# A change to a kernel

A Trainium2 kernel in raw Bass. Each change is traced through the code before it is run; then its result is given, and at the end why.

## The inputs

From the reference program:

~~~python
D_MODEL = 1024
BATCH = 1
SEQ = 256
DEPTH = 1
DEC_BATCH = 8
DEC_SEQ = 1
PAST_LEN = 2048
PAGE_SIZE = 128
SSD_HEADS = 16
SSD_HEADDIM = 64
SSD_D = SSD_HEADS * SSD_HEADDIM
SSD_GROUPS = 2
D_STATE = 128
CONV_W = 4
CONV_DIM = SSD_D + 2 * SSD_GROUPS * D_STATE
SSD_CHUNK = 64
HG_HEADS = 8
HG_DK = 128
HG_DV = 128
HG_D = HG_HEADS * HG_DV
HG_CHUNK = 32
D_MIX = SSD_D + HG_D
IN_SPLITS = (SSD_D, CONV_DIM, SSD_HEADS, HG_HEADS * HG_DK, HG_HEADS * HG_DK, HG_D, HG_D)
IN_COLS = sum(IN_SPLITS)
N_EGROUPS = 4
EXPERTS_PER_GROUP = 4
N_EXPERTS = N_EGROUPS * EXPERTS_PER_GROUP
EXPERT_FF = 512
TOP_K = 2
PLE_DIM = 256
EPS = 1e-6
kernel_name = 'hybrid_ssd_hgrn2_hmoe_decode_step'
~~~

The reference program's inputs, by name, type and shape:

~~~text
x_prompt: float32 [1, 256, 1024]
x_sample: float32 [8, 1, 1024]
state_ssm: float32 [1, 8, 16, 64, 128]
state_conv: float32 [1, 8, 3, 1536]
state_hgrn: float32 [1, 8, 8, 128, 128]
p_prompt: float32 [1, 1, 256, 256]
p_sample: float32 [1, 8, 1, 256]
norm_mix_w: float32 [1, 1024]
w_in: float32 [1, 1024, 6672]
conv_w: float32 [1, 4, 1536]
conv_b: float32 [1, 1536]
dt_bias: float32 [1, 16]
a_log: float32 [1, 16]
d_skip: float32 [1, 16]
ssd_norm_w: float32 [1, 1024]
lb_logits: float32 [2, 1024]
hg_norm_w: float32 [1, 1024]
w_out: float32 [1, 2048, 1024]
norm_ffn_w: float32 [1, 1024]
w_router_group: float32 [1, 1024, 4]
b_router_group: float32 [1, 4]
w_router_expert: float32 [1, 1024, 16]
b_router_expert: float32 [1, 4, 4]
w_exp_gate: float32 [1, 16, 1024, 512]
w_exp_up: float32 [1, 16, 1024, 512]
w_exp_down: float32 [1, 16, 512, 1024]
norm_ple_w: float32 [1, 1024]
w_ple_gate: float32 [1, 1024, 1024]
w_ple_proj: float32 [1, 256, 1024]
final_norm_w: float32 [1024]
~~~

## The kernel

This version passes the check below. Parts that the changes do not touch are left out, as marked.

~~~python
from contextlib import ExitStack
import concourse.bass as bass
import numpy as np
from concourse import mybir
ALU = mybir.AluOpType
ACT = mybir.ActivationFunctionType
AX = mybir.AxisListType
F32 = mybir.dt.float32
P = 128
D = 1024
NP_, NS = 256, 8
T = NP_ + NS
KT = D // P
H, HD, N = 16, 64, 128
G = 2
# ... lines 16 to 18 left out
HH, DK, DV = 8, 128, 128
E, EG, EPG, FF = 16, 4, 4, 512
# ... lines 21 to 24 left out
ARENA = 43400
# ... lines 26 to 28 left out
P_X, P_Q, P_F, P_V, P_Z, P_G = 0, 12, 20, 28, 36, 44
NPROJ = 52
# ... lines 31 to 33 left out
K_IOTA = K_W4 + 4
K_TOK = K_IOTA + 384
K_EPS = K_TOK + 3
K_N = K_EPS + 1
R_CW, R_CB, R_SN, R_HN, R_MIX, R_FFN, R_PLE, R_FIN, R_LB = 0, 48, 60, 68, 76, 84, 92, 100, 108
# ... lines 39 to 59 left out
        self.at = {}
    def add(self, *name):
        self.at[name] = len(self.at)
    def __getitem__(self, name):
        return self.at[name if isinstance(name, tuple) else (name,)]
class ExpertSems:
    def __init__(self, sem, k):
        def pair(name):
# ... lines 68 to 74 left out
        self.rows, self.sent = pair("rows"), pair("sent")
def make_jobs():
    a, v = JobList(), JobList()
    for ft in range(KT):
# ... lines 79 to 86 left out
    for tt in range(2):
# ... lines 88 to 91 left out
    for g in range(G):
# ... lines 93 to 97 left out
    for n in range(P_F - 4, P_V + 4):
        a.add("proj", n)
# ... lines 100 to 103 left out
    for i in range(2):
        a.add("st", i)
    for n in range(P_V + 4, P_V + 8):
        a.add("proj", n)
    for tt in range(2):
# ... lines 109 to 112 left out
    for h in range(HH):
        for tt in range(2):
            for b in range(2):
                v.add("lv", h, tt, b)
        v.add("off", h)
        if h:
            v.add("os", h - 1)
# ... lines 120 to 130 stand in the diff
    for c in range(KT):
        v.add("mix", c)
    a.add("norm", 1)
    v.add("rt")
    for tt in range(3):
# ... lines 136 to 139 left out
    for ft in range(KT):
        v.add("yt", ft)
# ... lines 142 to 148 left out
    for tt in range(3):
# ... lines 150 to 152 left out
def build(nc, ins, outs, consts):
    ja, jv = make_jobs()
    ds = bass.ds
    def dram(name, shape):
        return nc.dram_tensor(name, shape, F32, kind="Internal").ap()
    bc_rows = dram("bc_rows", (NS, 2 * G * N))
    v_rows = dram("v_rows", (NS, HH * DV))
# ... lines 160 to 166 left out
    with ctx:
        def sb(name, shape):
            return ctx.enter_context(nc.sbuf_tensor(name, shape, F32))
        def sem(name):
            return ctx.enter_context(nc.semaphore(name))
        K = sb("K", [P, K_N])
# ... lines 173 to 180 left out
        arena = sb("arena", [P, ARENA])
        used = [0]
        def carve(*shape, at=None):
            if at is not None:
                used[0] = at
            n = int(np.prod(shape))
            v = arena[:, used[0]:used[0] + n]
            used[0] += n
            assert used[0] <= ARENA, used[0]
            if len(shape) == 1:
                return v
            names = "abcd"[:len(shape)]
            return v.rearrange(f"p ({' '.join(names)}) -> p {' '.join(names)}",
                               **{c: s for c, s in zip(names, shape)})
        PR = carve(NPROJ, T)
        W = carve(2, 4096)
        smalls = carve(900)
        early = used[0]
        CV = carve(CT, T)
        vtok = carve(2, D)
        temp = used[0]
        slot0 = early + 2 * KT * T
        xdt = carve(2, D)
        xw = carve(2, D)
        btok = carve(2, G * N)
        CBm = carve(G, 384)
# ... lines 207 to 216 stand in the diff
        drow = carve(P)
        crow = carve(CONV)
        convu = carve(CT, NS, 3)
        assert used[0] <= decode
        AM = carve(2, H, P, at=P_Z * T)
        rows_a = vtok[:, :, :].rearrange("p a b -> p (a b)")
        tail, bcs = rows_a[:, 0:CONV], rows_a[0:NS, CONV:CONV + 2 * G * N]
# ... lines 224 to 230 stand in the diff
        klt = carve(2, 2, P)
        assert used[0] <= decode
        KL = [carve(2, NP_, at=KT * T), carve(2, NP_)]
        assert used[0] <= P_Q * T
        stage_h = carve(HH, DV, at=early)
        vb = carve(2, HH * DV)
        assert used[0] <= early + CT * T
        vss = stage_h[0:NS, :, :].rearrange("p a b -> p (a b)")
        KK = sq
        ysq, osq, ms = PR[:, P_Z:P_Z + 8], PR[:, P_V:P_V + 8], PR[:, P_Q:P_Q + 8]
        htok = carve(3, D, at=early)
        EW = [carve(3, 4096, at=slot0), carve(3, 4096, at=0)]
        xg = carve(2, D)
        xgT = carve(2, KT, P)
        sil = carve(2, FF)
        act = carve(2, FF)
# ... lines 247 to 253 stand in the diff
        slot1 = carve(3, E)
        pairs = carve(3, 2, D, at=0)
        acc = carve(3, D)
        WP = carve(2, 4096, at=slot0)
        wpp = carve(2, D)
        ptok = carve(3, PLE)
        assert used[0] <= slot0 + 12288
        pT = carve(2, T, at=12288)
# ... lines 262 to 264 left out
        def small(*shape):
# ... lines 266 to 268 left out
            assert sm[0] <= 900
# ... lines 270 to 284 left out
        av = small(3, H)
        wdec = small(2, H)
        ea = small(H)
        DX = small(NS, KT)
        EX = small(NS, KT)
        xds = small(NS, KT)
        yss = small(NS, KT)
# ... lines 292 to 303 left out
        row_of = ctx.enter_context(nc.sbuf_tensor("rows", [P, 2, 3 * E], mybir.dt.uint32))
        most = ctx.enter_context(nc.sbuf_tensor("most", [P, 1], mybir.dt.int32))
        dtx = sq[0:NS, 0:4, :].rearrange("p a b -> p (a b)")[:, 0:D]
        eax = sq[0:NS, 4:8, :].rearrange("p a b -> p (a b)")[:, 0:D]
        bank = [ctx.enter_context(nc.psum_tensor(f"bank{i}", [P, 512], F32)) for i in range(8)]
        a_full, a_took = sem("a_full"), sem("a_took")
        v_full, v_took = sem("v_full"), sem("v_took")
# ... lines 311 to 317 stand in the diff
        sq_done, norm_done = sem("sq_done"), sem("norm_done")
        dve, o_dve = sem("dve"), sem("o_dve")
# ... lines 320 to 324 left out
        am_ready = sem("am_ready")
        xw_ready = sem("xw_ready")
# ... lines 327 to 334 stand in the diff
        hg_sig, hg_fk = sem("hg_sig"), sem("hg_fk")
        drow_ready = sem("drow_ready")
        mixers_done = sem("mixers_done")
        lb_exp, lb_in = sem("lb_exp"), sem("lb_in")
        qk_ready, kl_ready = sem("qk_ready"), sem("kl_ready")
        at_ready = sem("at_ready")
        vs_out, vb_in = sem("vs_out"), [sem("vb_in0"), sem("vb_in1")]
# ... lines 342 to 358 left out
        def _(eng):
            eng.dma_start(K[:, :], consts).then_inc(ld_k, 16)
            for i, (t0, n) in enumerate(TOK):
                src = ins["x_prompt"][0, t0:t0 + n] if i < 2 else ins["x_sample"][:, 0]
                eng.dma_start(xtok[0:n, i], src).then_inc(ld_x[i], 16)
            starts = ([C_X + 512 * g for g in range(3)] + [C_Q + 512 * g for g in range(6)] +
                      [C_Z + 512 * g for g in range(2)] + [C_Q + 3 * D + 512 * g for g in range(2)])
            for g, c in enumerate(starts):
                if g >= 2:
                    eng.wait_ge(a_full, ja["proj", 4 * g - 5] + 1)
                eng.dma_start(W[:, g % 2].rearrange("p (k c) -> p k c", k=KT), w_in[:, :, c:c + 512]
                              ).then_inc(w_slot[g % 2], 16)
            def w_out_group(g):
                if g < 2:
                    eng.wait_ge(a_full, ja["proj", 4 * (11 + g) + 3] + 1)
# ... lines 374 to 388 left out
            def ple_weights(done):
                eng.dma_start(ptok[:, 0:2], ins["p_prompt"][0, 0].rearrange("(t p) c -> p t c", p=P)).then_inc(done, 16)
                eng.dma_start(ptok[0:NS, 2], ins["p_sample"][0, :, 0]).then_inc(done, 16)
# ... lines 392 to 396 left out
            eng.wait_ge(a_took, ja["sth", HH - 1] + 1)
# ... lines 398 to 428 left out
            for k in range(TOP_K):
                r = pair_rows[k * T:(k + 1) * T]
                eng.dma_start(pairs[:, 0:2, k], r[0:NP_].rearrange("(t p) d -> p t d", p=P)).then_inc(pair_in, 16)
                eng.dma_start(pairs[0:NS, 2, k], r[NP_:T]).then_inc(pair_in, 16)
            for tt, (t0, n) in enumerate(TOK):
                eng.wait_ge(a_took, ja["out", tt, 1] + 1)
                dst = outs[0][0, t0:t0 + n] if tt < 2 else outs[1][:, 0]
                eng.dma_start(dst, ostage[0:n, tt]).then_inc(o_store, 16)
# ... lines 437 to 451 stand in the diff
            eng.dma_start(dtb, ins["dt_bias"][0:1].to_broadcast([P, H])).then_inc(ld_s, 16)
            eng.dma_start(alog, ins["a_log"][0:1].to_broadcast([P, H])).then_inc(ld_s, 16)
            eng.dma_start(wr[:, :, 0:4], ins["w_router_group"][0].rearrange("(k p) c -> p k c", p=P)).then_inc(ld_r, 16)
            eng.dma_start(wr[:, :, 4:20], ins["w_router_expert"][0].rearrange("(k p) c -> p k c", p=P)).then_inc(ld_r, 16)
            eng.dma_start(rb[:, 0:4], ins["b_router_group"][0:1].to_broadcast([P, 4])).then_inc(ld_r, 16)
            eng.dma_start(rb[:, 4:20], ins["b_router_expert"][0:1].rearrange("o g e -> o (g e)").to_broadcast([P, E])
                          ).then_inc(ld_r, 16)
# ... lines 459 to 473 stand in the diff
            eng.wait_ge(bcs_out, 16)
            for b in range(2):
                bc_load(b)
            eng.wait_ge(a_took, ja["tail", 2] + 1)
            eng.dma_start(outs[3][0, 0], tail[0:3]).then_inc(tail_out, 16)
            eng.dma_start(outs[6][0, :, 2], tail[3:11]).then_inc(tail_out, 16)
            for b in range(NS):
# ... lines 481 to 487 stand in the diff
            def s2_store(b):
                eng.wait_ge(s2_new, HH * (b + 1))
# ... lines 490 to 495 stand in the diff
            eng.dma_start(outs[2][0, 0].rearrange("h p n -> (h p) n").rearrange("(f q) n -> q f n", q=P),
                          stage).then_inc(st_out, 16)
            eng.wait_ge(a_took, ja["vs", 1] + 1)
            eng.dma_start(v_rows, vss).then_inc(vs_out, 16)
            eng.wait_ge(vs_out, 16)
            for b in range(2):
                vb_load(b)
            for b in range(NS):
                s2_store(b)
                if b + 2 < NS:
# ... lines 506 to 509 left out
            eng.wait_ge(a_took, ja["sth", HH - 1] + 1)
            eng.dma_start(outs[4][0, 0].rearrange("h k v -> k h v"), stage_h).then_inc(store, 16)
            n_store += 1
            eng.wait_ge(store, 16 * n_store)
# ... lines 514 to 520 stand in the diff
            for p in range(2):
                eng.memset(xg[:, p], 0.0).then_inc(xg_clear, 1)
            def gather(m, t, base):
# ... lines 524 to 526 left out
                eng.indirect_dma_start(
                    out=xg[:, p], out_offset=None, in_=h_rows,
                    in_offset=bass.IndirectOffsetOnAxis(ap=row_of[:, 0, base + t:base + t + 1], axis=0),
                    bounds_check=T - 1, oob_is_err=False).then_inc(m.rows[p], 16)
# ... lines 531 to 558 left out
        def _(eng):
            mm = nc.tensor.matmul
# ... lines 561 to 563 left out
            def open_a(*name):
                n = ja[name]
# ... lines 566 to 572 left out
            def norm_part(k, c):
                ps = open_a("norm", k) if c == 0 else bank[ja["norm", k] % 4]
                eng.wait_ge(sq_done, k * KT + c + 1)
                last = mm(ps[:, 0:T], ones, sq[:, c], start=(c == 0), stop=(c == KT - 1))
                if c == KT - 1:
                    last.then_inc(a_full, 1)
            eng.wait_ge(ld_k, 16)
            for ft in range(KT):
                ps = open_a("xT", ft)
                for i, (t0, n) in enumerate(TOK):
                    if ft == 0:
# ... lines 584 to 599 stand in the diff
                ps = bank[(n_bank + j) % 4]
                for k in range(KT):
                    last = mm(ps[:, 0:T], w[:, k, j * P:(j + 1) * P], hT[:, k], start=(k == 0), stop=(k == KT - 1))
                last.then_inc(a_full, 1)
            def proj_group(g):
                eng.wait_ge(w_slot[g % 2], 16 * (g // 2 + 1))
                for j in range(4):
                    if g == 0 and j == 0:
                        eng.wait_ge(norm_done, KT)
                    n = ja["proj", 4 * g]
                    proj_tile(g % 2, j, n, n)
# ... lines 611 to 614 left out
            for i, (t0, n) in enumerate(TOK):
                for k in range(KT):
                    last = mm(ps[0:n, H * i:H * i + H], hT[:, k, t0:t0 + n], wdt[:, k], start=(k == 0), stop=(k == KT - 1))
# ... lines 618 to 632 left out
            last.then_inc(a_full, 1)
# ... lines 634 to 644 left out
            after = K[:, K_AFTER:K_AFTER + P]
            mm(ps[:, 0:H], after, av[:, 0], start=True, stop=False)
            mm(ps[:, 0:H], ones, av[:, 1], start=False, stop=True)
            mm(ps[:, H:2 * H], after, av[:, 1], start=True, stop=True).then_inc(a_full, 1)
            for i in range(3):
# ... lines 650 to 652 left out
                last.then_inc(a_full, 1)
# ... lines 654 to 666 left out
            def diff(h):
                ps = open_a("diff", h)
                eng.wait_ge(am_ready, 2)
# ... lines 670 to 673 left out
                mm(ps[:, NP_:384], AM[:, 1, h], causal, start=True, stop=True, skip_group_check=True).then_inc(a_full, 1)
# ... lines 675 to 690 left out
            for i in range(2):
# ... lines 692 to 697 left out
                last.then_inc(a_full, 1)
            proj_group(8)
            eng.wait_ge(a_took, ja["proj", P_V + 7] + 1)
            for tt in range(2):
                for half in range(2):
# ... lines 703 to 706 left out
                    last.then_inc(a_full, 1)
            for half in range(2):
# ... lines 709 to 711 left out
                last.then_inc(a_full, 1)
            def levels(h):
                qk, hl = QK[h // 2 % 2], h % 2
# ... lines 715 to 728 left out
                mm(ps[:, 0:P], qk[:, hl, 7, 0:P], qk[:, hl, 7, P:NP_], start=True, stop=True).then_inc(v_full, 1)
# ... lines 730 to 735 left out
            def head_out(h):
                hl = h % 2
                hc = slice(h * P, (h + 1) * P)
                ps = open_a("klt", h)
                eng.wait_ge(kl_ready, h // 2 + 1)
                for tt in range(2):
                    last = nc.tensor.transpose(ps[:, tt * P:(tt + 1) * P], KL[h // 2 % 2][:, hl, tt * P:(tt + 1) * P], ident)
                last.then_inc(a_full, 1)
                ps = open_a("o", h)
                eng.wait_ge(at_ready, 2 * (h + 1))
                eng.wait_ge(v_took, jv["off", h] + 1)
                mm(ps[:, 0:NP_], vtok[:, 0, hc], AT[:, hl, 0:NP_], start=True, stop=False, skip_group_check=True)
                mm(ps[:, P:NP_], vtok[:, 1, hc], AT[:, hl, NP_:384], start=False, stop=True, skip_group_check=True
                   ).then_inc(a_full, 1)
                ps = open_a("sth", h)
                eng.wait_ge(a_took, ja["klt", h] + 1)
                for tt in range(2):
                    last = mm(ps[:, 0:DV], klt[:, hl, tt], vtok[:, tt, hc], start=(tt == 0), stop=(tt == 1))
                last.then_inc(a_full, 1)
            for h in range(HH):
# ... lines 756 to 758 left out
                if h == Y_NORM_AT:
                    for g in range(G):
                        ps = open_a("yn", g)
                        eng.wait_ge(sq_m, 1)
                        for j in range(4):
                            last = mm(ps[:, 0:T], ones, ysq[:, 4 * g + j], start=(j == 0), stop=(j == 3))
                        last.then_inc(a_full, 1)
                g = 9 + h // 2
# ... lines 767 to 775 stand in the diff
                s = (13 + g) % 2
                if 0 in ks:
# ... lines 778 to 783 left out
                for k in ks:
                    if c == 0 and k >= KT:
                        eng.wait_ge(mixed, k + 1)
                    x = PR[:, k] if k < KT else PR[:, P_F + k - KT]
                    last = mm(ps[:, 0:T], w[:, k, (c % 2) * P:(c % 2) * P + P], x, start=(k == 0), stop=(k == 15))
# ... lines 789 to 792 left out
            for h in range(HH):
                ps = open_a("on", h)
                eng.wait_ge(sq_m, 2 + h // 4)
                mm(ps[:, 0:T], ones, osq[:, h], start=True, stop=True).then_inc(a_full, 1)
            for c in range(4):
                mix(c, range(KT, 16))
            for c in range(4, KT):
                mix(c, range(16))
                norm_part(1, c - 4)
            for c in range(4, KT):
                norm_part(1, c)
# ... lines 804 to 806 left out
            for i, (t0, n) in enumerate(TOK):
                for k in range(KT):
                    last = mm(ps[0:n, 20 * i:20 * i + 20], hT[:, k, t0:t0 + n], wr[:, k], start=(k == 0), stop=(k == KT - 1))
            last.then_inc(v_full, 1)
            for i, (t0, n) in enumerate(TOK):
                for half in range(2):
# ... lines 813 to 815 left out
                    last.then_inc(a_full, 1)
            eng.wait_ge(mt_ready, 3)
            ps = open_v("cnt")
            for i in range(4):
                c = slice(E * i, E * i + E)
                for k in range(min(i + 1, 3)):
                    last = mm(ps[:, c], ones if k < i else K[:, K_CAUSAL:K_CAUSAL + P], Mt[:, k],
                              start=(k == 0), stop=(k == min(i, 2)))
            last.then_inc(v_full, 1)
            def table(ps, turns, ready, used_, done):
# ... lines 826 to 832 stand in the diff
                wg = EW[p][:, 0].rearrange("p (k c) -> p k c", k=KT)
                eng.wait_ge(m.x_took, t * 2 + 2)
# ... lines 835 to 837 left out
                for k in range(KT):
                    last = mm(bank[p][:, :], xgT[:, p, k], wg[:, k], start=(k == 0), stop=(k == KT - 1))
                last.then_inc(m.g_full, 1)
            def turn_rows(m, t, h, p):
                eng.wait_ge(m.rows[p], h * 16 + 16)
# ... lines 843 to 847 left out
            def up(m, t, h, p, wait=True):
# ... lines 849 to 852 left out
                for k in range(KT):
                    last = mm(bank[4 + p][:, :], xgT[:, p, k], wu[:, k], start=(k == 0), stop=(k == KT - 1))
# ... lines 855 to 907 left out
            eng.wait_ge(a_took, ja["ht", 2, 1] + 1)
# ... lines 909 to 926 left out
            for c in range(2):
# ... lines 928 to 930 left out
                last.then_inc(a_full, 1)
            eng.wait_ge(norm_done, 3 * KT)
            for c in range(KT):
                w = WP[:, c // 4].rearrange("p (k c) -> p k c", k=KT)
                ps = open_a("pg", c)
                for k in range(KT):
                    last = mm(ps[:, 0:T], w[:, k, (c % 4) * P:(c % 4 + 1) * P], hT[:, k], start=(k == 0), stop=(k == KT - 1))
                last.then_inc(a_full, 1)
                ps = open_v("pp", c)
                eng.wait_ge(a_took, ja["pT", 1] + 1)
                for k in range(2):
                    last = mm(ps[:, 0:T], wpp[:, k, c * P:(c + 1) * P], pT[:, k], start=(k == 0), stop=(k == 1))
                last.then_inc(v_full, 1)
                if c > 4:
                    norm_part(3, c - 5)
            for c in range(3, KT):
                norm_part(3, c)
            eng.wait_ge(norm_done, 4 * KT)
            for i, (t0, n) in enumerate(TOK):
                for half in range(2):
# ... lines 951 to 953 left out
                    last.then_inc(a_full, 1)
        @block.scalar
        def _(eng):
            activation = nc.scalar.activation
            def full(*name):
# ... lines 959 to 964 stand in the diff
                eng.wait_ge(sem_, count)
                activation(sq[:, c], xT[:, c], ACT.Square).then_inc(sq_done, 1)
            eng.wait_ge(ld_k, 16)
            for ft in range(KT):
                ps = full("xT", ft)[:, 0:T]
                activation(sq[:, ft], ps, ACT.Square).then_inc(sq_done, 1)
                activation(xT[:, ft], ps, ACT.Copy).then_inc(a_took, 1)
# ... lines 972 to 976 left out
            def proj(n, func=ACT.Copy):
                activation(PR[:, n], full("proj", n)[:, 0:T], func).then_inc(a_took, 1)
            def conv_silu(c):
                eng.wait_ge(conv_done, c + 1)
                activation(CV[:, c], CV[:, c], ACT.Silu).then_inc(silu_done, 1)
            for n in range(CT):
                proj(n)
# ... lines 984 to 992 left out
            activation(ea[0:NS], av[0:NS, 2], ACT.Exp).then_inc(ea_ready, 1)
            for n in range(P_Q, P_Q + 4):
                proj(n)
            activation(btok[:, :, :].rearrange("p a b -> p (a b)"), full("btok")[:, :], ACT.Copy).then_inc(a_took, 1)
            activation(wdec[:, :, :].rearrange("p a b -> p (a b)"), full("w")[:, 0:2 * H], ACT.Exp).then_inc(a_took, 1)
            for i in range(3):
                activation(tail[0:11, i * 512:(i + 1) * 512], full("tail", i)[0:11, :], ACT.Copy).then_inc(a_took, 1)
            def f_gates(h):
                ps = full("proj", P_F + h)[:, 0:T]
                activation(KK[:, h], ps, ACT.Sigmoid, scale=-1.0).then_inc(hg_sig, 1)
                activation(PR[:, P_F + h], ps, ACT.Sigmoid).then_inc(a_took, 1)
            eng.wait_ge(v_full, jv["dts"] + 1)
            for b in range(NS):
                for n in (P_Q + 4 + 2 * b, P_Q + 5 + 2 * b):
                    if P_F <= n < P_V:
                        f_gates(n - P_F)
                    else:
                        proj(n)
                if b == 0:
                    eng.wait_ge(xds_ready, 1)
                if b >= 2:
                    eng.wait_ge(s1_new, KT * (b - 1))
                eng.wait_ge(bcb_in[b % 2], 16 * (b // 2 + 1))
                for f in range(KT):
                    activation(U1[:, b % 2, f], BCb[:, b % 2, (f // 4) * N:(f // 4 + 1) * N], ACT.Copy,
# ... lines 1018 to 1022 left out
            for i in range(2):
                activation(stage[:, 4 * i:4 * i + 4].rearrange("p a b -> p (a b)"), full("st", i)[:, :],
                           ACT.Copy).then_inc(a_took, 1)
            for n in range(P_V + 4, P_V + 8):
                proj(n)
            eng.wait_ge(tail_out, 32)
            eng.wait_ge(bcs_out, 16)
            for tt in range(2):
                for half in range(2):
                    activation(vtok[:, tt, 512 * half:512 * half + 512], full("vtok", tt, half)[:, :],
                               ACT.Copy).then_inc(a_took, 1)
            eng.wait_ge(v_took, jv["y", KT - 1] + 1)
            for half in range(2):
                activation(vss[:, 512 * half:512 * half + 512], full("vs", half)[0:NS, :], ACT.Copy).then_inc(a_took, 1)
            def decode_kv(b):
                eng.wait_ge(vb_in[b % 2], 16 * (b // 2 + 1))
# ... lines 1039 to 1048 stand in the diff
                    for g in range(G):
                        activation(rstd[:, g], full("yn", g)[:, 0:T], ACT.Ln, scale=1.0 / (SD // G), bias=eps
# ... lines 1051 to 1068 stand in the diff
                activation(ms[:, h], full("on", h)[:, 0:T], ACT.Ln, scale=1.0 / DV, bias=eps).then_inc(a_took, 1)
            eng.wait_ge(a_took, ja["on", HH - 1] + 1)
            for i in range(2):
# ... lines 1072 to 1075 left out
            def turned_rows(m, t, p):
                for half in range(2):
                    eng.wait_ge(m.x_full, t * 2 + (half + 1))
                    activation(xgT[:, p, 4 * half:4 * half + 4].rearrange("p k c -> p (k c)"), bank[2 + half][:, :],
                               ACT.Copy).then_inc(m.x_took, 1)
            def silu(m, t, p, wait=True):
# ... lines 1082 to 1084 left out
                activation(sil[:, p], bank[p][:, :], ACT.Silu).then_inc(m.g_took, 1)
            def turned_act(m, t, p):
                eng.wait_ge(m.t_full, t + 1)
                activation(actT[:, p].rearrange("p k c -> p (k c)"), bank[p][:, :], ACT.Copy).then_inc(m.t_took, 1)
# ... lines 1089 to 1105 left out
            for i, (t0, n) in enumerate(TOK):
                for half in range(2):
                    activation(htok[0:n, i, 512 * half:512 * half + 512], full("ht", i, half)[0:n, :],
                               ACT.Copy).then_inc(a_took, 1)
                eng.wait_ge(a_took, ja["ht", i, 1] + 1)
# ... lines 1111 to 1124 left out
            for c in range(2):
                activation(pT[:, c], full("pT", c)[:, 0:T], ACT.Copy).then_inc(a_took, 1)
# ... lines 1127 to 1135 left out
            for i, (t0, n) in enumerate(TOK):
                for half in range(2):
                    activation(ostage[0:n, i, 512 * half:512 * half + 512], full("out", i, half)[0:n, :],
                               ACT.Copy).then_inc(a_took, 1)
        @block.vector
        def _(eng):
            own = {dve: 0, o_dve: 0}
            def link(ins_, chain=dve):
                own[chain] += 1
                ins_.then_inc(chain, 1)
                eng.wait_ge(chain, own[chain])
            def full(*name):
                n = jv[name]
                eng.wait_ge(v_full, n + 1)
                return bank[4 + n % 4]
            def took(*name):
                eng.wait_ge(v_took, jv[name] + 1)
            def tt(out, a, b, op=ALU.mult):
                return nc.vector.tensor_tensor(out, a, b, op)
# ... lines 1155 to 1162 left out
            def spread(x, n):
                rows = x.shape[0]
                return x.rearrange("p (h o) -> p h o", o=1).to_broadcast([rows, x.shape[1], n])
            def norm(k, row):
                eng.wait_ge(a_took, ja["norm", k] + 1)
# ... lines 1168 to 1174 stand in the diff
            nc.vector.tensor_copy(prm[:, R_N:R_N + KT], full("prmD")[:, 0:KT]).then_inc(v_took, 1)
            nc.vector.tensor_copy(convu.rearrange("p c b k -> p (c b k)"), full("cst")[:, 0:288]).then_inc(v_took, 1)
            took("cst")
            l0, l1 = prm[:, R_LB:R_LB + HH], prm[:, R_LB + HH:R_LB + 2 * HH]
# ... lines 1179 to 1181 left out
            norm(0, R_MIX)
# ... lines 1183 to 1187 left out
            for c in range(CT):
                eng.wait_ge(a_took, ja["proj", c] + 1)
                raw, out = PR[:, c], CV[:, c]
                link(ts(out, raw, col(R_CW + 3 * CT + c), ALU.mult, col(R_CB + c), ALU.add))
                old = convu[:, c].rearrange("p b k -> p k b")
                for k in range(3):
                    s = 3 - k
                    stt(out[:, s:NP_], raw[:, 0:NP_ - s], col(R_CW + k * CT + c), out[:, s:NP_], ALU.mult, ALU.add)
                    last = stt(out[:, NP_:T], old[:, k], col(R_CW + k * CT + c), out[:, NP_:T], ALU.mult, ALU.add)
# ... lines 1197 to 1203 left out
            tt(dtr[0:NS, 2], ps[0:NS, 2 * H:3 * H], dtb[0:NS], ALU.add).then_inc(v_took, 1)
# ... lines 1205 to 1218 left out
            stt(av, dtv, -1.0, aneg.rearrange("p (o h) -> p o h", o=1).to_broadcast([P, 3, H]),
                ALU.mult, ALU.mult).then_inc(dt_ready, 1)
            eng.wait_ge(dt_ready, 1)
            nc.vector.tensor_copy(dtx.rearrange("p (h q) -> p h q", q=HD), spread(dtv[0:NS, 2], HD)).then_inc(dtx_ready, 1)
            eng.wait_ge(ea_ready, 1)
# ... lines 1224 to 1231 stand in the diff
                       spread(dtv[:, i, 8 * half:8 * half + 8], HD)).then_inc(v_took, 1)
            nc.vector.tensor_copy(bcs, full("bcs")[0:NS, :]).then_inc(v_took, 1)
            for g in range(G):
                tt(CBm[:, g], full("cb", g)[:, 0:384], K[:, K_CAUSAL:K_CAUSAL + 384]).then_inc(v_took, 1)
# ... lines 1236 to 1239 left out
            tt(xds, CV[:, 0:KT, NP_:T].rearrange("p f b -> p b f"), DX).then_inc(xds_ready, 1)
            eng.wait_ge(a_took, ja["w"] + 1)
# ... lines 1242 to 1259 stand in the diff
                    prm[:, R_N:R_N + KT].rearrange("p (o f) -> p o f", o=1).to_broadcast([P, NS, KT])))
            eng.wait_ge(a_took, ja["tail", 2] + 1)
            link(tt(PR[:, 0:KT, NP_:T].rearrange("p f b -> p b f"), yss, DX, ALU.add))
            def forget(h):
# ... lines 1264 to 1266 left out
                ts(PR[:, P_F + h], PR[:, P_F + h], oml[:, h:h + 1], ALU.mult, lb[:, h:h + 1], ALU.add).then_inc(hg_fk, 1)
            def halves(x, s):
                y = x.rearrange("p h (n w s) -> p h n w s", w=2, s=s)
# ... lines 1270 to 1287 stand in the diff
                    Rl, Rr = halves(R, s)
                    Ll, Lr = halves(L, s)
                    ol, orr = halves(qk[:, :, a], s)
                    tt(ol, kl, Ll).then_inc(qk_ready, 1)
                    if a:
                        eng.wait_ge(dve, own[dve])
                    own[dve] += 1
                    tt(Ll, Ll, last_of(Rr, s)).then_inc(dve, 1)
                    tt(orr, qr, Rr).then_inc(qk_ready, 1)
                    eng.wait_ge(dve, own[dve])
# ... lines 1298 to 1311 stand in the diff
                    ).then_inc(v_took, 1)
            for h in range(H):
                eng.wait_ge(a_took, ja["diff", h] + 1)
# ... lines 1315 to 1318 left out
            eng.wait_ge(a_full, ja["st", 1] + 1)
            eng.wait_ge(st_out, 16)
            tree(1)
            def mask(h, i, b):
# ... lines 1323 to 1325 left out
                tt(LVt[:, i, 4 * b:4 * b + 4].rearrange("p a b -> p (a b)"), full("lv", h, i, b)[:, :],
                   K[:, K_LM + 512 * b:K_LM + 512 * b + 512]).then_inc(v_took, 1)
# ... lines 1328 to 1331 left out
            y = PR[:, 0:KT]
            o = PR[:, P_F:P_F + HH]
            for h in range(HH):
# ... lines 1335 to 1337 left out
                if h >= 2:
                    eng.wait_ge(a_full, ja["o", h - 2] + 1)
# ... lines 1340 to 1343 left out
                if h:
                    nc.vector.tensor_copy(o[:, :, NP_ + h - 1], full("os", h - 1)[:, 0:HH]).then_inc(v_took, 1)
                eng.wait_ge(s2_in[h % 2], 16 * (h // 2 + 1))
                for k in range(HH):
                    eng.wait_ge(u2_ready, h * HH + k + 1)
                    st = S2[:, h % 2, k]
# ... lines 1350 to 1356 stand in the diff
                if h == HH - 1:
                    eng.wait_ge(sd_m, 1)
                    eng.wait_ge(y_raw, 1)
                    for f in range(KT):
                        stt(y[:, f], y[:, f], col(R_SN + f), rstd[:, f // 4], ALU.mult, ALU.mult).then_inc(mixed, 1)
            nc.vector.tensor_copy(o[:, :, T - 1], full("os", HH - 1)[:, 0:HH]).then_inc(v_took, 1)
            for h in range(HH):
                if h % 4 == 0:
                    eng.wait_ge(sq_m, 2 + h // 4)
                    eng.wait_ge(a_took, ja["proj", P_G + KT - 1] + 1)
                last = stt(o[:, h], o[:, h], col(R_HN + h), PR[:, P_G + h], ALU.mult, ALU.mult)
# ... lines 1368 to 1374 left out
            norm(1, R_FFN)
# ... lines 1376 to 1385 left out
            w4 = K[:, K_W4:K_W4 + 4].rearrange("p (o e) -> p o e", o=1).to_broadcast([P, 3, 4])
# ... lines 1387 to 1392 left out
            nc.vector.tensor_copy(rt[0:NS, 2], ps[0:NS, 40:60]).then_inc(v_took, 1)
# ... lines 1394 to 1432 left out
            tokid = K[:, K_TOK:K_TOK + 3]
            nc.vector.tensor_copy(rv[:, :, :, 0], spread(tokid, E))
            link(nc.vector.tensor_copy(rv[:, :, :, 1], gates[:, :, :]))
            nc.vector.memset(rv[:, :, :, 3], 1.0)
            link(stt(rs[:, 17], rs[:, 15], float(T), bc(tokid), ALU.mult, ALU.add))
            link(nc.vector.tensor_copy(rv[:, :, :, 2].rearrange("p t (g e) -> p t g e", g=EG),
# ... lines 1439 to 1442 left out
            nc.vector.tensor_reduce(most[:, :], ps[:, 3 * E:4 * E], AX.X, ALU.max).then_inc(v_took, 1)
            took("cnt")
# ... lines 1445 to 1453 stand in the diff
                return nc.vector.tensor_copy(tabf[:, first:first + turns].rearrange("p t c -> p (t c)"),
                                             ps[:, 0:4 * turns])
            def row_numbers(turns, first, chain):
                f = tabf[:, first:first + turns]
                link(ts(f[:, :, 3], f[:, :, 3], -FAR, ALU.mult, FAR, ALU.add), chain)
                link(tt(row_of[:, 0, first:first + turns], f[:, :, 0], f[:, :, 3], ALU.add), chain)
                return tt(row_of[:, 1, first:first + turns], f[:, :, 2], f[:, :, 3], ALU.add)
# ... lines 1461 to 1505 left out
            for ft in range(KT):
                tt(xT[:, ft], xT[:, ft], full("yt", ft)[:, 0:T], ALU.add).then_inc(v_took, 1)
            norm(2, R_PLE)
            for c in range(KT):
                ps = full("pp", c)
                eng.wait_ge(a_took, ja["pg", c] + 1)
# ... lines 1512 to 1520 left out
def kernel(**inputs):
# ... lines 1522 to 1524 left out
    arrays, ins = {}, {}
    for name in _INS:
        x = np.ascontiguousarray(inputs[name])
        arrays[f"in_{name}"] = x
        ins[name] = nc.dram_tensor(f"in_{name}", x.shape, mybir.dt.from_np(x.dtype), kind="ExternalInput").ap()
# ... lines 1530 to 1535 left out
~~~

## The check

Each version is built for the chip and then run in the instruction-level simulator with its race detector on. The run must end, and the outputs must be finite and agree with the reference within bounds. A version can fail by a data race, a semaphore race, a deadlock, NaN or inf, wrong values, a read of memory that it has not written, or a refusal by the build. The simulator fills memory that was never written with NaN and refuses most reads of bytes that still belong to an earlier tile.

## Change 1, to the kernel above

~~~diff
--- before.py
+++ after.py
@@ -120,11 +120,13 @@
         if h == Y_NORM_AT:
             for g in range(G):
                 a.add("yn", g)
-        for n in range(2):
-            a.add("proj", P_Z + 2 * h + n)
-        a.add("o", h)
-        a.add("klt", h)
-        a.add("sth", h)
+        a.add("proj", P_Z + 2 * h)
+        if h:
+            for name in ("klt", "o", "sth"):
+                a.add(name, h - 1)
+        a.add("proj", P_Z + 2 * h + 1)
+    for name in ("klt", "o", "sth"):
+        a.add(name, HH - 1)
     v.add("os", HH - 1)
     for h in range(HH):
         a.add("on", h)
@@ -207,10 +209,9 @@
         EM = carve(4, 384)
         stage = carve(KT, P)
         decode = used[0]
-        S1 = carve(2, KT, N)
         BCb = carve(2, 2 * G * N)
         U1 = carve(2, KT, N)
-        S2 = carve(2, HH, DV)
+        S1 = carve(4, KT, N)
         assert used[0] <= ARENA
         xtok = carve(3, D, at=temp)
         prow = carve(P)
@@ -224,7 +225,8 @@
         QK = [carve(2, 8, NP_, at=decode)]
         R = carve(2, NP_)
         L = carve(2, NP_)
-        assert used[0] <= decode + 5120
+        S2 = carve(2, HH, DV, at=decode + 5120)
+        assert used[0] <= ARENA
         QK.append(carve(2, 8, NP_, at=temp))
         LVt = carve(2, 8, P)
         AT = carve(2, 384)
@@ -247,7 +249,7 @@
         actT = carve(2, 4, P)
         ys = carve(2, D)
         assert used[0] <= early
-        OH = carve(2, 3, P, at=slot0 + 12288)
+        OH = carve(4, 3, P, at=slot0 + 12288)
         rv = carve(3, E, 4)
         tabf = carve(3 * E, 4)
         Mt = carve(3, E)
@@ -311,7 +313,7 @@
         ld_k = sem("ld_k")
         ld_x = [sem(f"ld_x{i}") for i in range(3)]
         tail_out, st_out = sem("tail_out"), sem("st_out")
-        ld_p = sem("ld_p")
+        ld_p, ld_prm = sem("ld_p"), sem("ld_prm")
         ld_s = sem("ld_s")
         ld_r = sem("ld_r")
         w_slot = [sem("w_slot0"), sem("w_slot1")]
@@ -327,8 +329,8 @@
         dtx_ready = sem("dtx_ready")
         m_ready = sem("m_ready")
         bcs_out, bcb_in = sem("bcs_out"), [sem("bcb_in0"), sem("bcb_in1")]
-        s1_in = [sem("s1_in0"), sem("s1_in1")]
-        s1_new, s1_out = sem("s1_new"), [sem("s1_out0"), sem("s1_out1")]
+        s1_in = [sem(f"s1_in{i}") for i in range(4)]
+        s1_new, s1_out = sem("s1_new"), [sem(f"s1_out{i}") for i in range(4)]
         xds_ready = sem("xds_ready")
         u1_ready, u1_used = sem("u1_ready"), sem("u1_used")
         store = sem("store")
@@ -437,15 +439,6 @@
             eng.wait_ge(o_store, 48)
         @block.gpsimd
         def _(eng):
-            for r, name, rows in ((R_CW, "conv_w", 48), (R_CB, "conv_b", 12), (R_SN, "ssd_norm_w", 8),
-                                  (R_HN, "hg_norm_w", 8), (R_MIX, "norm_mix_w", 8), (R_FFN, "norm_ffn_w", 8),
-                                  (R_PLE, "norm_ple_w", 8)):
-                src = ins[name][0]
-                src = (src.rearrange("k (c p) -> (k c) p", p=P) if name == "conv_w"
-                       else src.rearrange("(c p) -> c p", p=P))
-                eng.dma_start(prow[r:r + rows], src).then_inc(ld_p, 16)
-            eng.dma_start(prow[R_FIN:R_FIN + 8], ins["final_norm_w"].rearrange("(c p) -> c p", p=P)).then_inc(ld_p, 16)
-            eng.dma_start(prow[R_LB:R_LB + 16], ins["lb_logits"].rearrange("r (c p) -> (r c) p", p=P)).then_inc(ld_p, 16)
             eng.dma_start(dpair[0:KT], ins["d_skip"][0].rearrange("(f h) -> f h", h=2)).then_inc(ld_p, 16)
             eng.dma_start(crow[0:24], ins["state_conv"][0].rearrange("b k c -> (b k) c")).then_inc(ld_p, 16)
             eng.dma_start(wdt, w_in[:, :, C_DT:C_DT + H]).then_inc(ld_s, 16)
@@ -459,15 +452,15 @@
             eng.dma_start(outs[6][0, :, 0:2], ins["state_conv"][0, :, 1:3]).then_inc(store, 16)
             n_store = 1
             def s1_load(b):
-                eng.dma_start(S1[:, b % 2], ins["state_ssm"][0, b].rearrange("h p n -> (h p) n")
-                              .rearrange("(f q) n -> q f n", q=P)).then_inc(s1_in[b % 2], 16)
+                eng.dma_start(S1[:, b % 4], ins["state_ssm"][0, b].rearrange("h p n -> (h p) n")
+                              .rearrange("(f q) n -> q f n", q=P)).then_inc(s1_in[b % 4], 16)
             def s1_store(b):
                 eng.wait_ge(s1_new, KT * (b + 1))
                 eng.dma_start(outs[5][0, b].rearrange("h p n -> (h p) n").rearrange("(f q) n -> q f n", q=P),
-                              S1[:, b % 2]).then_inc(s1_out[b % 2], 16)
+                              S1[:, b % 4]).then_inc(s1_out[b % 4], 16)
             def bc_load(b):
                 eng.dma_start(BCb[:, b % 2], bc_rows[b:b + 1].to_broadcast([P, 2 * G * N])).then_inc(bcb_in[b % 2], 16)
-            for b in range(2):
+            for b in range(4):
                 s1_load(b)
             eng.wait_ge(v_took, jv["bcs"] + 1)
             eng.dma_start(bc_rows, bcs[:, :]).then_inc(bcs_out, 16)
@@ -481,7 +474,8 @@
                 s1_store(b)
                 if b + 2 < NS:
                     bc_load(b + 2)
-                    eng.wait_ge(s1_out[b % 2], 16 * (b // 2 + 1))
+                if 2 <= b < NS - 2:
+                    eng.wait_ge(s1_out[b - 2], 16)
                     s1_load(b + 2)
             def s2_load(b):
                 eng.dma_start(S2[:, b % 2], ins["state_hgrn"][0, b].rearrange("h k v -> k h v")).then_inc(s2_in[b % 2], 16)
@@ -490,6 +484,8 @@
                 eng.dma_start(outs[7][0, b].rearrange("h k v -> k h v"), S2[:, b % 2]).then_inc(s2_out[b % 2], 16)
             def vb_load(b):
                 eng.dma_start(vb[:, b % 2], v_rows[b:b + 1].to_broadcast([P, HH * DV])).then_inc(vb_in[b % 2], 16)
+            for p in range(4):
+                eng.wait_ge(s1_out[p], 16 * 2)
             for b in range(2):
                 s2_load(b)
             eng.wait_ge(a_took, ja["st", 1] + 1)
@@ -514,7 +510,6 @@
             eng.wait_ge(tail_out, 32)
             eng.wait_ge(st_out, 16)
             for p in range(2):
-                eng.wait_ge(s1_out[p], 16 * 4)
                 eng.wait_ge(s2_out[p], 16 * 4)
             eng.memset(chips[:, 0:1], 0.0).then_inc(mixers_done, 1)
             eng.wait_ge(v_full, jv["mix", KT - 1] + 1)
@@ -584,16 +579,17 @@
                         eng.wait_ge(ld_x[i], 16)
                     last = nc.tensor.transpose(ps[:, t0:t0 + n], xtok[0:n, i, ft * P:(ft + 1) * P], ident[0:n, 0:n])
                 last.then_inc(a_full, 1)
-            for ft in range(KT):
-                norm_part(0, ft)
-            eng.wait_ge(ld_p, 16 * 11)
+            eng.wait_ge(ld_prm, 16 * 9)
             nc.tensor.transpose(open_v("prm")[:, 0:R_N], prow[0:R_N], ident[0:R_N, 0:R_N]).then_inc(v_full, 1)
             eng.wait_ge(drow_ready, 1)
             nc.tensor.transpose(open_v("prmD")[:, 0:KT], drow[0:KT], ident[0:KT, 0:KT]).then_inc(v_full, 1)
             ps = open_v("cst")
+            eng.wait_ge(ld_p, 32)
             for c in range(CT):
                 last = nc.tensor.transpose(ps[:, 24 * c:24 * c + 24], crow[0:24, c * P:(c + 1) * P], ident[0:24, 0:24])
             last.then_inc(v_full, 1)
+            for ft in range(KT):
+                norm_part(0, ft)
             def proj_tile(slot, j, first, n_bank):
                 w = W[:, slot].rearrange("p (k c) -> p k c", k=KT)
                 bank_a(first + j)
@@ -767,9 +763,12 @@
                 if h % 2 == 0:
                     eng.wait_ge(w_slot[g % 2], 16 * (g // 2 + 1))
                 for j in range(2):
-                    n = ja["proj", P_Z + 2 * h + j] - 2 * (h % 2) - j
-                    proj_tile(g % 2, 2 * (h % 2) + j, n, n)
-                head_out(h)
+                    if j and h:
+                        head_out(h - 1)
+                    jw = 2 * (h % 2) + j
+                    n = ja["proj", P_Z + 2 * h + j] - jw
+                    proj_tile(g % 2, jw, n, n)
+            head_out(HH - 1)
             decode_out(HH - 1)
             def mix(c, ks):
                 g = c // 2
@@ -826,7 +825,7 @@
                 for t in range(turns):
                     eng.wait_ge(ready, t + 1)
                     for i in range(3):
-                        last = mm(ps[:, 4 * t:4 * t + 4], OH[:, t % 2, i], rv[:, i, t % E], start=(i == 0), stop=(i == 2))
+                        last = mm(ps[:, 4 * t:4 * t + 4], OH[:, t % 4, i], rv[:, i, t % E], start=(i == 0), stop=(i == 2))
                     last.then_inc(used_ if t < turns - 1 else done, 1)
             table(open_v("tab"), E, oh_ready, oh_used, v_full)
             def gate(m, t, h, p, wait=True):
@@ -959,6 +958,15 @@
                 n = ja[name]
                 eng.wait_ge(a_full, n + 1)
                 return bank[n % 4]
+            for r, name, rows in ((R_CW, "conv_w", 48), (R_CB, "conv_b", 12), (R_SN, "ssd_norm_w", 8),
+                                  (R_HN, "hg_norm_w", 8), (R_MIX, "norm_mix_w", 8), (R_FFN, "norm_ffn_w", 8),
+                                  (R_PLE, "norm_ple_w", 8)):
+                src = ins[name][0]
+                src = (src.rearrange("k (c p) -> (k c) p", p=P) if name == "conv_w"
+                       else src.rearrange("(c p) -> c p", p=P))
+                eng.dma_start(prow[r:r + rows], src).then_inc(ld_prm, 16)
+            eng.dma_start(prow[R_FIN:R_FIN + 8], ins["final_norm_w"].rearrange("(c p) -> c p", p=P)).then_inc(ld_prm, 16)
+            eng.dma_start(prow[R_LB:R_LB + 16], ins["lb_logits"].rearrange("r (c p) -> (r c) p", p=P)).then_inc(ld_prm, 16)
             def root(k):
                 activation(rstd[:, 1], full("norm", k)[:, 0:T], ACT.Sqrt, scale=1.0 / D, bias=eps).then_inc(a_took, 1)
             def square(c, sem_, count):
@@ -1039,10 +1047,18 @@
                 for h in range(HH):
                     x = vb[:, b % 2, h * DV:(h + 1) * DV]
                     activation(x, x, ACT.Copy, scale=KK[:, h, NP_ + b:NP_ + b + 1]).then_inc(u2_ready, 1)
+            def head_take(h):
+                hl = h % 2
+                if h == 0:
+                    eng.wait_ge(st_out, 16)
+                activation(klt[:, hl].rearrange("p a b -> p (a b)"), full("klt", h)[:, 0:NP_], ACT.Copy).then_inc(a_took, 1)
+                activation(PR[:, P_F + h, 0:NP_], full("o", h)[:, 0:NP_], ACT.Copy).then_inc(a_took, 1)
+                if h == 0:
+                    eng.wait_ge(vs_out, 16)
+                activation(stage_h[:, h], full("sth", h)[:, 0:DV], ACT.Copy).then_inc(a_took, 1)
             eng.wait_ge(hg_fk, 2 * HH)
             decode_kv(0)
             for h in range(HH):
-                hl = h % 2
                 if h == Y_NORM_AT:
                     eng.wait_ge(y_raw, 1)
                     activation(ysq, PR[:, 0:KT], ACT.Square).then_inc(sq_m, 1)
@@ -1051,18 +1067,15 @@
                                    ).then_inc(a_took, 1)
                     eng.wait_ge(a_took, ja["yn", 1] + 1)
                     activation(rstd[:, :, :], rstd[:, :, :], ACT.Exp, scale=-0.5).then_inc(sd_m, 1)
-                for j in range(2):
-                    proj(P_Z + 2 * h + j, ACT.Silu)
-                if h == 0:
-                    eng.wait_ge(st_out, 16)
-                activation(klt[:, hl].rearrange("p a b -> p (a b)"), full("klt", h)[:, 0:NP_], ACT.Copy).then_inc(a_took, 1)
-                activation(PR[:, P_F + h, 0:NP_], full("o", h)[:, 0:NP_], ACT.Copy).then_inc(a_took, 1)
-                if h == 0:
-                    eng.wait_ge(vs_out, 16)
-                activation(stage_h[:, h], full("sth", h)[:, 0:DV], ACT.Copy).then_inc(a_took, 1)
+                proj(P_Z + 2 * h, ACT.Silu)
+                if h:
+                    head_take(h - 1)
+                proj(P_Z + 2 * h + 1, ACT.Silu)
                 if h < HH - 1:
                     decode_kv(h + 1)
+            head_take(HH - 1)
             eng.wait_ge(v_took, jv["os", HH - 1] + 1)
+            eng.wait_ge(a_took, ja["sth", HH - 1] + 1)
             for i in range(2):
                 activation(osq[:, 4 * i:4 * i + 4], PR[:, P_F + 4 * i:P_F + 4 * i + 4], ACT.Square).then_inc(sq_m, 1)
             for h in range(HH):
@@ -1168,7 +1181,7 @@
                 link(nc.vector.reciprocal(rstd[:, 0], rstd[:, 1]))
                 for ft in range(KT):
                     stt(hT[:, ft], xT[:, ft], col(row + ft), rstd[:, 0], ALU.mult, ALU.mult).then_inc(norm_done, 1)
-            eng.wait_ge(ld_p, 16 * 11)
+            eng.wait_ge(ld_p, 32)
             nc.vector.tensor_copy(drow[0:KT].rearrange("f (h p) -> f h p", h=2), spread(dpair[0:KT], HD)
                                   ).then_inc(drow_ready, 1)
             nc.vector.tensor_copy(prm[:, 0:R_N], full("prm")[:, 0:R_N]).then_inc(v_took, 1)
@@ -1224,8 +1237,6 @@
             nc.vector.tensor_copy(eax.rearrange("p (h q) -> p h q", q=HD), spread(ea[0:NS], HD)).then_inc(dtx_ready, 1)
             after = K[:, K_AFTER:K_AFTER + P].rearrange("p (o s) -> p o s", o=1).to_broadcast([P, H, P])
             for i in range(2):
-                tt(AM[:, i], after, spread(av[:, i], P)).then_inc(am_ready, 1)
-            for i in range(2):
                 for half in range(2):
                     tt(xdt[:, i, 512 * half:512 * half + 512].rearrange("p (h q) -> p h q", q=HD),
                        full("xs", i, half)[:, :].rearrange("p (h q) -> p h q", q=HD),
@@ -1242,18 +1253,20 @@
             for i in range(2):
                 tt(xw[:, i].rearrange("p (h q) -> p h q", q=HD), xdt[:, i].rearrange("p (h q) -> p h q", q=HD),
                    spread(wdec[:, i], HD)).then_inc(xw_ready, 1)
+            for i in range(2):
+                tt(AM[:, i], after, spread(av[:, i], P)).then_inc(am_ready, 1)
             for b in range(NS):
                 s = b % 2
-                eng.wait_ge(s1_in[s], 16 * (b // 2 + 1))
+                eng.wait_ge(s1_in[b % 4], 16 * (b // 4 + 1))
                 eng.wait_ge(bcb_in[s], 16 * (b // 2 + 1))
                 for f in range(KT):
                     eng.wait_ge(u1_ready, b * KT + f + 1)
-                    st = S1[:, s, f]
+                    st = S1[:, b % 4, f]
                     stt(st, st, EX[:, b, f:f + 1], U1[:, s, f], ALU.mult, ALU.add).then_inc(u1_used, 1)
                 for f in range(KT):
                     eng.wait_ge(u1_used, b * KT + f + 1)
                     nc.vector.tensor_tensor_reduce(
-                        U1[:, s, f], S1[:, s, f], BCb[:, s, (G + f // 4) * N:(G + f // 4 + 1) * N], 1.0, 0.0,
+                        U1[:, s, f], S1[:, b % 4, f], BCb[:, s, (G + f // 4) * N:(G + f // 4 + 1) * N], 1.0, 0.0,
                         ALU.mult, ALU.add, yss[:, b, f:f + 1]).then_inc(s1_new, 1)
             eng.wait_ge(s1_new, NS * KT)
             link(tt(DX, CV[:, 0:KT, NP_:T].rearrange("p f b -> p b f"),
@@ -1270,18 +1283,18 @@
                 return y[:, :, :, 0], y[:, :, :, 1]
             def last_of(x, s):
                 return x[:, :, :, s - 1:s].to_broadcast([P, 2, NP_ // (2 * s), s])
-            def tree(pair):
+            def tree(pair, first=0, stop=8):
                 h = slice(2 * pair, 2 * pair + 2)
                 f2 = PR[:, P_F + 2 * pair:P_F + 2 * pair + 2, 0:NP_]
                 q2 = PR[:, P_Q + 2 * pair:P_Q + 2 * pair + 2, 0:NP_]
                 k2 = KK[:, h, 0:NP_]
                 qk = QK[pair % 2]
-                if pair >= 2:
+                if pair >= 2 and first == 0:
                     eng.wait_ge(v_full, jv["off", 2 * pair - 3] + 1)
-                    eng.wait_ge(a_full, ja["klt", 2 * pair - 3] + 1)
-                nc.vector.tensor_copy(R, f2)
-                link(nc.vector.memset(L, 1.0))
-                for a in range(8):
+                if first == 0:
+                    nc.vector.tensor_copy(R, f2)
+                    link(nc.vector.memset(L, 1.0))
+                for a in range(first, stop):
                     s = 2 ** a
                     ql, qr = halves(q2, s)
                     kl, kr = halves(k2, s)
@@ -1298,14 +1311,17 @@
                     if a < 7:
                         own[dve] += 1
                         tt(Rr, Rr, last_of(Rl, s)).then_inc(dve, 1)
-                tt(KL[pair % 2], k2, L).then_inc(kl_ready, 1)
+                if stop == 8:
+                    if pair >= 2:
+                        eng.wait_ge(a_full, ja["klt", 2 * pair - 3] + 1)
+                    tt(KL[pair % 2], k2, L).then_inc(kl_ready, 1)
             for h in range(HH):
                 eng.wait_ge(hg_sig, h + 1)
                 eng.wait_ge(a_took, ja["proj", P_F + h] + 1)
                 forget(h)
             eng.wait_ge(hg_fk, 2 * HH)
-            for s in range(2):
-                eng.wait_ge(s1_out[s], 16 * 4)
+            for s in range(4):
+                eng.wait_ge(s1_out[s], 16 * 2)
             tree(0)
             def y_take(f):
                 stt(PR[:, f, 0:NP_], CV[:, f, 0:NP_], col(R_N + f), full("y", f)[:, 0:NP_], ALU.mult, ALU.add
@@ -1350,7 +1366,9 @@
                     stt(st, st, PR[:, P_F + k, NP_ + h:NP_ + h + 1], vb[:, h % 2, k * DV:(k + 1) * DV],
                         ALU.mult, ALU.add).then_inc(s2_new, 1)
                 if h % 2 and h < HH - 3:
-                    tree(h // 2 + 2)
+                    tree(h // 2 + 2, 0, 4)
+                elif h % 2 == 0 and 0 < h < HH - 2:
+                    tree(h // 2 + 1, 4, 8)
                 if h == Y_NORM_AT - 2:
                     eng.wait_ge(a_took, ja["proj", P_Z + KT - 1] + 1)
                     tt(y, y, PR[:, P_Z:P_Z + KT]).then_inc(y_raw, 1)
@@ -1445,9 +1463,9 @@
             def one_hots(turns, first, ready, used_):
                 for t in range(turns):
                     c = (first + t) // E
-                    if t >= 2:
-                        eng.wait_ge(used_, t - 1)
-                    tt(OH[:, t % 2], K[:, K_IOTA + P * c:K_IOTA + P * c + P].rearrange("p (o s) -> p o s", o=1)
+                    if t >= 4:
+                        eng.wait_ge(used_, t - 3)
+                    tt(OH[:, t % 4], K[:, K_IOTA + P * c:K_IOTA + P * c + P].rearrange("p (o s) -> p o s", o=1)
                        .to_broadcast([P, 3, P]),
                        slot1[:, :, t % E:t % E + 1].to_broadcast([P, 3, P]), ALU.is_equal).then_inc(ready, 1)
             def tables(ps, turns, first):
~~~

### Trace

1. The diff, in order.
   - Job list `a`: `klt/o/sth` of head h-1 now sit between the two proj jobs of head h.
   - Carve: `S1` has 4 slots after `BCb` and `U1`; `S2` moves to `at=decode + 5120`.
   - `OH` grows from 2 to 4 slots.
   - New semaphores: `ld_prm`, four `s1_in`, four `s1_out`.
   - The nine `prow` DMAs move from gpsimd to the scalar queue.
   - The s1 loop prefetches four batches.
   - `s1_out` waits move ahead of `s2_load`.
   - PE does `prm/prmD/cst` before `norm_part(0)`, and `head_out` runs one head late.
   - ACT gains `head_take`.
   - Vector forms `AM` after `xw`, and `tree` is split into 0..4 and 4..8.
   - `one_hots` uses `t % 4`.

2. Job order. PE for head h issues proj 2h, then `head_out(h-1)` as klt, o, sth, then proj 2h+1. ACT takes proj, klt, o, sth, proj. For h=0 both skip the trio; after h=7 both run it for head 7. The list has the same order. Bank for j=1, h=3: jw=3, n=ja-3, `bank[(n+3)%4]`, which is the job's own bank. Counts and banks agree.

3. Can the late `head_out` deadlock? Vector at head h waits `ja["o", h-2]`, now issued in PE pass h-1. That pass needs `at_ready` 2(h-1) and `off` of head h-2, both from vector pass h-2. The lines opening each PE pass (756 to 758) are left out; the v list (lv h, off h, os h-1) implies the order levels, then os. Levels h-1 are drained by vector pass h-1, which precedes the waiting pass. No cycle shows.

4. Split tree. Vector at h=1 runs `tree(2,0,4)`, at h=2 `tree(2,4,8)`, at h=3 `tree(3,0,4)`, at h=4 `tree(3,4,8)`. `R` and `L` have no other writer in printed lines between halves, and halves never interleave across pairs. The first half waits `off` of heads 1 or 3 before overwriting `QK`. The second waits `klt` of heads 1 or 3 before `KL`: klt 1 is in PE pass 2, which needs vector's masks from pass 1 and its level takes in pass 2, before the tree call. `kl_ready` reaches 3 before head 4 needs it. The `dve` count carries on through `own[dve]`. This holds.

5. `Y_NORM_AT` is unseen, but `y_raw` waits on proj 43, which followed `head_out(2)` before and still does. No new edge.

6. Does `osq` square stale `o`? The added `eng.wait_ge(a_took, ja["sth", HH - 1] + 1)` covers ACT's own last copy, and `os` covers column T-1.

7. Arena in floats. PR 52·264=13728; W to 21920; smalls to 22820 (early); CV 12·264 to 25988; vtok to 28036; xdt 30084; xw 32132; btok 32644; CBm 33412; EM 34948; stage 35972 = decode. BCb 1024 + U1 2048 + S1 4096 = 7168, ending at 43140, under 43400. S2 is decode+5120..7168, ending at 43140 too. It fits.

8. S2 now lies on S1 slots 2 and 3. Each slot has two stores, so 32. Pool waits `s1_out[p], 16 * 2` for all four before `s2_load`, and vector waits the same before `tree(0)` writes QK, R and L over BCb, U1 and S1. Stores follow `s1_new`, so the vector reads have ended. Closed by those two waits.

9. S1 ring. b=2 waits `s1_out[0]` 16, then loads batch 4 into slot 0; b=5 waits `s1_out[3]`, then loads batch 7 into slot 3. Vector b=4 waits `s1_in[0]` 32, b=7 `s1_in[3]` 32. The second load of a slot starts after the first was consumed and stored, so a 16 cannot be filled by mixed DMAs. The Trainium skill's DMA page warns of exactly that sharing; here no slot has two loads in flight.

10. `prow`: 7+2 DMAs make 144 = `16 * 9`. `ld_p` keeps dpair and crow, 32. Scalar is a legal DMA issuer by the same page. PE waits `ld_prm` before `prow` and `ld_p` before `crow`; vector waits `ld_p` before `dpair`. Vector makes `drow` before taking `prm`, so PE's wait on `drow_ready` needs nothing later. The later overwrite by `xw` comes after vector's `full("prm")`.

11. `AM` late: PE waits `am_ready` 2 in `diff`. Vector now first needs xs, bcs, cb, dts and w; the `diff` definition stands after w is issued. The call sites are left out, but vector reaches AM before its s1 loop and before its `diff` waits. `av` is not rewritten in printed lines, and the PR rows from P_Z are filled only later.

12. `one_hots`: t=4 waits used 1 (turn 0 read, slot 0); t=15 waits 12 (turn 11, slot 3). PE reads `t % 4`. For the next table, `done` after turn 15 covers slots 0 to 3.

13. OH growth shifts what follows. OH starts at slot0+12288 = 27044+12288 = 39332 and ends at 40868; rv to 41060; tabf to 41252; Mt to 41300; slot1 to 41348. S2 slot 0 is 41092..42116. So tabf, Mt and slot1 now overlap S2 slot 0; before, slot1 ended at 40580, clear of S2. Is the store of batch 6 (last user of slot 0) ordered before vector's writes there? Pool alone visibly waits `s2_out[p], 16 * 4`, then raises `mixers_done`. PE's `os` reads are closed by `full`. For the DMA read, vector needs an order after that store, such as `mixers_done` or a chain from it; vector's lines 1368 to 1374, 1376 to 1385, 1387 to 1392 and 1394 to 1432 are left out, and no printed line waits on `mixers_done`, though some engine must. This place stays undecided: the overlap is certain, the missing order is not.

14. Weighing. Every printed deadlock and count question closes. The riskiest new pair is Mt/slot1/tabf against the last S2 slot 0 store. It would be a data race if vector does not follow `mixers_done`. That semaphore exists to release mixer memory to the routing stage, and the printed lines establish no fault there. The riskiest access with a visible guard, S2 over S1, is closed by `eng.wait_ge(s1_out[p], 16 * 2)`. The forecast is a pass, with a data race as the main alternative.

Verdict before the run: it passes the check (chance of passing: 57 in 100).

### Result

The version passed the check.

## Why change 1 passed

A near version failed with a data race:

~~~text
RaceCondition: Single-core race (core 0)
READ(arena) without proper synchronization with prior op WRITE(arena) which is DVE instruction #602, but this READ is only synchronized with DVE instructions through #590.
Prior Instruction I-5154 : DVE TensorTensor out=[dt.float32@arena_set+29060:[[43400, 128], [2048, 2], [32, 8], [1, 16]]] in=[dt.float32@sq_set+1584:[[2112, 128], [264, 2], [32, 8], [1, 16]], dt.float32@arena_set+40580:[[43400, 128], [32, 16], [1, 16]]] op=AluOpType.mult  update:S[qk_ready]++1
[cut]
~~~

From that version to this one:

~~~diff
--- before.py
+++ after.py
@@ -1076,4 +1076,5 @@
             head_take(HH - 1)
             eng.wait_ge(v_took, jv["os", HH - 1] + 1)
+            eng.wait_ge(a_took, ja["sth", HH - 1] + 1)
             for i in range(2):
                 activation(osq[:, 4 * i:4 * i + 4], PR[:, P_F + 4 * i:P_F + 4 * i + 4], ACT.Square).then_inc(sq_m, 1)
@@ -1367,5 +1368,5 @@
                 if h % 2 and h < HH - 3:
                     tree(h // 2 + 2, 0, 4)
-                elif 1 < h < HH - 2:
+                elif h % 2 == 0 and 0 < h < HH - 2:
                     tree(h // 2 + 1, 4, 8)
                 if h == Y_NORM_AT - 2:
~~~

The weakest place is the guard on the split tree. `tree(pair, 4, 8)` overwrites levels 4 to 7 of `QK[pair % 2]` and then `KL`, and its second half has no wait on PE's reads of that same pair's `QK`. It must therefore run once per pair.

With `elif h % 2 == 0 and 0 < h < HH - 2`, the first halves run at h=1 (pair 2) and h=3 (pair 3), the second halves at h=2 and h=4. Passes 5 and 6 run none.

The near version had `elif 1 < h < HH - 2`. At h=5 the first test fails, since 5 < 5 is false, and the `elif` holds. So `tree(3, 4, 8)` ran again.

The message fits. Its output `arena_set+29060` is temp 28036 + 4·256, which is `QK[1]` level 4. Its input `sq_set+1584` is 6·264, `KK` of head 6, so pair 3. Its other input, 40580, is `L`. The unordered reader is cut from the message; likely it is PE's `levels` matmul on `QK[1]`, released by the first run's `qk_ready` counts.

The added `sth` wait orders ACT's square after its own last copies; no run isolates it. The deciding rule, one write per release of the reader, comes from the code and the message.

The trace in hindsight. The forecast was right. Step 4 decided it: its list of calls, h=1 to h=4, is what the passing guard gives, though it does not say that passes 5 and 6 select no branch; pass 5 is where the near version broke. Step 6 correctly tied the `sth` wait to ACT's last copy. Steps 3, 5 and 11 leaned partly on left-out lines. Step 13 left open whether the `tabf`, `Mt` and `slot1` writes follow the last store from `S2` slot 0; the simulator reported no race there, but the ordering line is not printed, and the pass settles nothing about the chip.

To carry over. When a step is split into halves called from different loop passes, evaluate the branch guards for every trip, including those after the last intended call, and check that each half runs exactly once per pair.
